# A change to a kernel

A Trainium2 kernel in raw Bass. Each change is traced through the code before it is run; then its result is given, and at the end why.

## The inputs

From the reference program:

~~~python
D_MODEL = 1024
BATCH = 1
SEQ = 256
DEPTH = 1
N_MEM = 256
D_MIX = D_MODEL
D_MLSTM = D_MIX // 2
N_MLSTM_HEADS = 4
MLSTM_HEAD_DIM = D_MLSTM // N_MLSTM_HEADS
MLSTM_CHUNK = 128
CONV_WIDTH = 5
D_GMLP = D_MIX - D_MLSTM
N_GMLP_GROUPS = 4
GMLP_GROUP_DIM = D_GMLP // N_GMLP_GROUPS
GMLP_CHUNK = 128
N_GATES = 4 * N_MLSTM_HEADS
PROJ_COLS = 4 * D_MLSTM + N_GATES + 2 * D_GMLP
N_XATTN_HEADS = 4
XATTN_HEAD_DIM = D_MODEL // N_XATTN_HEADS
N_EXPERT_GROUPS = 4
EXPERTS_PER_GROUP = 8
N_EXPERTS = N_EXPERT_GROUPS * EXPERTS_PER_GROUP
TOP_K_IN_GROUP = 2
D_EXPERT = D_MODEL // 2
MOE_BLOCK = 128
RMS_EPS = 1e-6
LN_EPS = 1e-5
NEG_INIT = -1e30
DEPTH_2 = 2
N_BRANCHES = 3
NORM_EPS = 1e-6
D_HYENA = 512
HYENA_EMB_DIM = 33
HYENA_FILTER_ORDER = 64
HYENA_FAST_DECAY_PCT = 0.3
HYENA_SLOW_DECAY_PCT = 1.5
HYENA_DECAY_TARGET = 1e-2
GLA_HEADS = 4
GLA_KEY_DIM = 512
GLA_VALUE_DIM = 512
GLA_HEAD_K = GLA_KEY_DIM // GLA_HEADS
GLA_HEAD_V = GLA_VALUE_DIM // GLA_HEADS
GLA_CHUNK = 64
def setup_inputs(seed=0):
    out = dict(first_inputs(seed))
    for name, value in second_inputs(seed + 1).items():
        if name != "x":
            out[name + "_2"] = value
    return out
def setup_inputs(seed=0):
    import zlib
    import numpy as np
    out = dict(_drawn_inputs(seed))
    spreads = {}
    factors = {'conv_b': 4.993, 'b_rg': 8.0, 'ln_v_b': 5.698}
    for name, (base, spread) in spreads.items():
        noise = np.random.default_rng([zlib.crc32(name.encode()), seed]).standard_normal(out[name].shape)
        drawn = base * np.exp(spread * noise) if base else spread * noise
        out[name] = jnp.asarray(drawn.astype(out[name].dtype))
    for name, factor in factors.items():
        out[name] = (out[name] * factor).astype(out[name].dtype)
    return out
~~~

## The kernel

This version passes the check below. Parts that the changes do not touch are left out, as marked.

~~~python
import concourse.bass as bass
from concourse import mybir
import contextlib
import numpy as np
F32 = mybir.dt.float32
F32R = mybir.dt.float32r
BF16 = mybir.dt.bfloat16
I32 = mybir.dt.int32
ALU = mybir.AluOpType
ACT = mybir.ActivationFunctionType
AX = mybir.AxisListType
T = 256
# ... lines 13 to 16 left out
U_MOE = 33
GROUPS = 16
UNITS_PER_GROUP = 12
U_B2 = U_MOE + GROUPS * UNITS_PER_GROUP
# ... lines 21 to 27 left out
N_UNITS = U_B2 + (2 * L_CHUNKS + 1) // 2
# ... lines 29 to 48 left out
def constants():
    s = np.arange(128)[:, None]
    t = np.arange(128)[None, :]
    c = np.zeros((128, N_CON), np.float32)
    def put(name, a):
        c[:a.shape[0], CON[name]:CON[name] + a.shape[1]] = a
    put("ident", (s == t).astype(np.float32))
    put("ones", np.ones((128, 128), np.float32))
    put("le", (s <= t).astype(np.float32))
    put("ge", (s >= t).astype(np.float32))
    put("lt", (s < t).astype(np.float32))
    put("mf", np.where(s <= t, 0.0, NEG).astype(np.float32))
    put("mb", np.where(s >= t, 0.0, NEG).astype(np.float32))
    oh = np.zeros((4, 4, 128), np.float32)
# ... lines 63 to 65 left out
    put("iota", np.broadcast_to(np.arange(64, dtype=np.float32)[None], (128, 64)))
    le = (s <= t).astype(np.float32)
    cf = np.concatenate([le - le[:, 63:64], le[:, 63:64], 1.0 - le[:, 63:64]], axis=1)
    ge = (s >= t).astype(np.float32)
    cb = np.concatenate([ge - ge[:, 64:65], ge[:, 64:65], 1.0 - ge[:, 64:65]], axis=1)
    put("cf", cf.astype(np.float32))
    put("cb", cb.astype(np.float32))
    m1 = np.ones((128, 128), np.float32)
# ... lines 74 to 76 left out
    put("m2", np.concatenate([(s > t).astype(np.float32)[:64, :64]] * 2, axis=0))
    edge = np.ones((4, 16), np.float32)
# ... lines 79 to 83 left out
    put("lrone", ((s == 16) | (s == 48)).astype(np.float32))
    put("edge", np.broadcast_to(edge.reshape(1, 64), (128, 64)))
    return c
def dft_tables():
    s = np.arange(256, dtype=np.float64)[:, None]
    w = 2.0 * np.pi * (np.arange(256, dtype=np.float64)[None, :] + 0.5) / 512.0
    a = s * w
    out = np.zeros((128, 4, 2, 256), np.float32)
    out[:, 0] = np.cos(a).reshape(2, 128, 256).transpose(1, 0, 2)
    out[:, 1] = np.sin(a).reshape(2, 128, 256).transpose(1, 0, 2)
    out[:, 2] = (np.cos(a).T / 256.0).reshape(2, 128, 256).transpose(1, 0, 2)
    out[:, 3] = (np.sin(a).T / 256.0).reshape(2, 128, 256).transpose(1, 0, 2)
    return out.reshape(128, 2048)
def filter_tables():
    L = T
    t = np.linspace(0.0, 1.0, L, dtype=np.float32)[:, None]
    w = (2.0 * np.pi * np.arange(L, dtype=np.float32)[:, None] / L).astype(np.float32)
    f = np.linspace(1e-4, 15, 16, dtype=np.float32)[None, :]
    ang = (f * w).astype(np.float32)
    z = np.concatenate([t, np.cos(ang), -np.sin(ang)], axis=-1).astype(np.float32)
    mx, mn = np.log(1e-2) / 0.3, np.log(1e-2) / 1.5
    deltas = np.linspace(mn, mx, 512, dtype=np.float32)
    decay = np.exp(-t * np.abs(deltas)).astype(np.float32)
    return np.ascontiguousarray(z.T), np.ascontiguousarray(decay.reshape(2, 128, 512).transpose(1, 0, 2).reshape(128, 1024))
class Signal:
    def __init__(self, nc, name, step=1):
        self.sem, self.step, self.n, self.at, self.known = nc.alloc_semaphore(name), step, 0, {}, False
    def up(self, *event):
        self.n += self.step
        if event:
            assert self.at.setdefault(event, self.n) == self.n, (self.sem.name, event)
        return self.sem, self.step
# ... lines 116 to 121 left out
class Port:
    def __init__(self, engine=None):
        self.engine, self.met, self.chunk = engine, {}, 0
    def wait_ge(self, sem, value):
        if self.met.get(sem.name, 0) < value:
            self.met[sem.name] = value
            if self.engine:
                self.engine.wait_ge(sem, value)
    def then_inc(self, sem, step):
        return self
    def matmul(self, *a, **k):
        return self.engine.matmul(*a, **k) if self.engine else self
# ... lines 134 to 161 left out
    def dma_start(self, *a):
        return self.engine.dma_start(*a) if self.engine else self
# ... lines 164 to 180 left out
BASE = 16896
R = 7
NH = 6
LAHEAD = 4
CAP = 64
WARM = 12
B2 = 2 * U_B2
MAGIC = 1.5 * 2.0 ** 23
C1, C2 = 6.28125, float(np.float32(2 * np.pi - 6.28125))
C3 = float(np.float32(2 * np.pi - 6.28125 - np.float64(np.float32(C2))))
PI_LO = float(np.nextafter(np.float32(np.pi), np.float32(0)))
SC = 128 ** -0.5
XS = 256 ** -0.5
CON_WIDTH = {"iota": 64, "onehot": 512, "cf": 130, "cb": 130, "m2": 64, "edge": 64, "lrone": 1}
LOW_ON_POOL = {1, 3} | {B2 + l * L_CHUNKS + L_AT[n] + i for l, n, i in
                        ((0, "v", 0), (0, "v", 3), (0, "g", 0), (0, "g", 2),
# ... lines 197 to 205 stand in the diff
    home = {u: u % R for u in range(U_MOE)}
    home.update(FIRST_HOMES)
    follow, u = {}, max(FIRST_HOMES) + 1
    for v in range(U_MOE, U_B2):
        slot = home[v]
        if u < LAST_UNIT.get(slot, N_UNITS):
            home[u] = slot
            follow[v] = u
            u += 1
    assert u == U_B2 + R
    for u in range(u, N_UNITS):
        home[u] = home[u - R]
    return home, follow
class Region:
    def __init__(self, nc, start, end):
        self.nc, self.o, self.end = nc, start, end
    def __call__(self, name, shape, dt=F32, keep=True):
        n = 2 if dt == BF16 else 4
        for w in shape[1:]:
            n *= w
        t = self.nc.alloc_sbuf_tensor_at(name, shape, dt, offset=self.o)
        if keep:
            self.o += (n + 31) // 32 * 32
        assert self.o <= self.end, (name, self.o, self.end)
        return t
class Memory:
    def __init__(self, nc):
        def at(name, shape, off, dt=F32):
            return nc.alloc_sbuf_tensor_at(name, shape, dt, offset=off)
        fix = Region(nc, BASE, 229344)
# ... lines 236 to 238 left out
        LA_AT = fix.o
# ... lines 240 to 253 left out
        self.RING = fix("RING", [128, R, 2048], keep=False)
        self.RINGL = fix("RINGL", [128, R, 2048], F32R)
        Z, ZEND = fix.o, fix.end
        self.P = [nc.alloc_psum_tensor(f"P{i}", [128, 512], F32) for i in range(8)]
        z = Region(nc, Z, ZEND)
        self.KT = z("KT", [128, 8, 256])
        self.MEM = z("MEM", [128, 2, 1024], keep=False)
# ... lines 261 to 272 left out
        self.GV = z("GV", [128, 2, 512], keep=False)
# ... lines 274 to 289 left out
        WF_AT = Z + 34816
        WR_AT = WF_AT + 16384
        assert WR_AT + 8192 <= K1_AT - 8192
        z = Region(nc, Z, K1_AT - 8192)
        XT_AT = z.o
        self.XT = z("XT", [128, 2, 8, 256])
        self.ST = z("ST", [128, 2, 2, 256], F32R)
        GS_AT = z.o
        self.GS = z("GS", [128, 512])
        self.HT = z("HT", [128, 4, 128])
        self.YSH = z("YSH", [128, 1024], F32R)
        self.SS = z("SS", [128, 2, 256], F32R)
        self.SW = z("SW", [128, 2, 256])
        self.RS = z("RS", [128, 7, 64])
        self.MB = z("MB", [128, 2, 32], BF16)
        self.YSL = at("YSL", [128, 1024], CONS_AT + 4 * CON["le"], F32R)
        assert CON["le"] + 1024 <= CON["iota"]
        assert z.o <= WF_AT
# ... lines 308 to 320 stand in the diff
        self.WR = zr("WR", [128, 8, 40])
        self.WRH = zr("WRH", [128, 8, 40], F32R)
        self.WRL = zr("WRL", [128, 8, 40], F32R)
        self.LGT = zr("LGT", [40, 256])
        self.LG = zr("LG", [128, 2, 40])
        self.BRB = zr("BRB", [128, 40])
        self.BRD = zr("BRD", [40, 40])
        self.LTB = zr("LTB", [128, 128], BF16)
        self.ONB = zr("ONB", [128, 128], BF16)
        self.RXH = at("RXH", [128, 4, 256], Z + 16384, F32R)
        self.RXL = at("RXL", [128, 4, 256], Z + 28672, F32R)
        self.RUH = at("RUH", [128, 4, 256], Z, F32R)
        self.RUL = at("RUL", [128, 4, 256], Z + 4096, F32R)
        self.RT = at("RT", [128, 5, 80], Z + 16384)
        self.NHI = at("NHI", [128, 2, 1024], HB_AT, F32R)
        self.NLO = at("NLO", [128, 2, 1024], LB_AT, F32R)
        self.XN2 = at("XN2", [128, 2, 1024], WF_AT + 4096)
        self.H32 = at("H32", [128, 8, 256], XT_AT)
        self.WF = at("WF", [128, 4, 1024], WF_AT + 4096)
        assert WF_AT + 4096 + 16384 <= K1_AT - 8192
        self.GF = at("GF", [128, 2, 512], GS_AT)
        self.HTF = at("HTF", [128, 4, 256], GS_AT + 4096)
# ... lines 343 to 348 stand in the diff
        b2 = Region(nc, Z, K1_AT)
        self.MG = b2("MG", [128, 2, 1024])
        self.GSB = b2("GSB", [128, 2, 512])
        self.X0 = b2("X0", [128, 4, 256])
        self.ZV = b2("ZV", [128, 4, 256])
        self.QPC = b2("QPC", [128, 2, 260])
        self.CVT = b2("CVT", [128, 2, 256])
        QT_AT = b2.o
        self.QT = b2("QT", [128, 4, 256])
        KT_AT = b2.o
        self.KTT = b2("KTT", [128, 4, 256])
        VV_AT = b2.o
        self.VV = b2("VV", [128, 2, 512])
        LAB_AT = b2.o
        self.LAB = b2("LAB", [128, 2, 2, 512])
        QE_AT = b2.o
        self.QE = b2("QE", [128, 2, 2, 130])
        self.KE = b2("KE", [128, 2, 2, 128])
# ... lines 367 to 374 left out
        self.PW = b2("PW", [128, 4, 128], keep=False)
# ... lines 376 to 391 left out
        assert SM_AT + 8192 <= K1_AT
# ... lines 393 to 407 left out
        for name, off in (("ek1", K1_AT), ("ef2", WF_AT + 8192), ("ef1", WF_AT), ("ewr", WR_AT), ("egs", Z + 20480),
                          ("ez", K1_AT - 8192), ("ext", Z + 8192), ("eha", HA_AT), ("ela", LA_AT), ("ew0", WH_AT),
                          ("ew1", WH_AT + 8192), ("ew2", WH_AT + 16384)):
# ... lines 411 to 445 left out
def spread(ap, *shape):
    return ap.unsqueeze(len(ap.shape)).broadcast_to(list(shape))
# ... lines 448 to 450 left out
class Signals:
    def __init__(self, nc):
        self.every = []
        def signal(name, step=1):
            self.every.append(Signal(nc, name, step))
            return self.every[-1]
        self.stream = signal("stream")
        self.unit = signal("unit")
        self.turned = signal("turned")
        self.turn = signal("turn")
        self.product = signal("product")
# ... lines 462 to 477 left out
        self.scale = signal("scale")
        self.norm_lo = signal("norm_lo")
        self.act_lo = signal("act_lo")
        self.drain = signal("drain")
        self.vec = signal("vec")
        self.conv = signal("conv")
        self.count = signal("count")
        self.resid = signal("resid")
        self.merged = signal("merged")
        self.gen_v = signal("gen_v")
        self.lo_p = signal("lo_p")
        self.cleared_p = signal("cleared_p")
        self.gained = signal("gained")
        self.pooled = signal("pooled")
        self.waved = signal("waved")
        self.landed = {name: signal(f"landed_{name}", 16) for name in (*range(R), *EXTRA)}
# ... lines 494 to 502 stand in the diff
        return self.lo_p if c in LOW_ON_POOL else self.lo
    def counted(self):
        for sig in self.every:
            sig.known, sig.total, sig.n = True, sig.n, 0
def fetch(e, m, s, A, u):
    e.dma_start(m.slot[m.home[u]], A["ws"][u]).then_inc(*s.landed[m.home[u]].up(u))
def hi_half(e, m, s, c):
    e.wait_ge(*s.landed[m.home[c // 2]][c // 2])
    if c >= B2 + NH or NH <= c < B2:
        e.wait_ge(*s.stream[c - NH])
    elif c >= B2:
        slot = f"ew{(c - B2) // 2}"
        e.wait_ge(*s.unit[max(u for u in range(U_MOE, U_B2) if m.home[u] == slot)])
    e.activation(m.hi(c), m.raw(c), ACT.Copy).then_inc(*s.hi.up(c))
def hi_halves(e, m, s, first, end):
# ... lines 518 to 526 left out
def square(e, m, s, x, column, scale, *event, width=512):
    n = s.square.n
    e.wait_ge(s.square.sem, n - 1)
    e.activation(m.JNK[:, n % 2 if n > 1 else 0, 0:width], x, ACT.Square, bias=0.0, scale=scale,
# ... lines 531 to 561 left out
def rstd_diagonal(e, m, s, tag, t, before=None):
# ... lines 563 to 883 left out
def scalar_mixer(e, m, s):
# ... lines 885 to 905 left out
    for kind in range(4):
        e.activation((m.IG if kind < 2 else m.FG)[:, kind % 2, :], m.P[m.bank[4]][32 * kind:32 * kind + 4, 0:256],
                     ACT.Identity, bias=m.par("gate_b", p=4, p0=32 * kind), scale=1.0).then_inc(*s.evac.up("gate", kind))
# ... lines 909 to 943 left out
    e.activation(rt, rt, ACT.Ln, bias=1.0).then_inc(*s.func.up("log f"))
# ... lines 945 to 953 left out
    for d in range(2):
        ta, tb = slice(d * 128, d * 128 + 128), slice((1 - d) * 128, (1 - d) * 128 + 128)
        e.activation(m.KWR[:, d, :], m.IG[:, d, ta], ACT.Exp, bias=at_end(m.NC[0:4, :, :], d, d)).then_inc(*s.func.up("kwr", d))
        e.activation(m.SI[:, d, :], m.NC[0:4, d, tb], ACT.Exp, bias=m.SM[0:4, 16 + d:17 + d]).then_inc(*s.func.up("si", d))
# ... lines 958 to 1043 left out
def scalar_conv_in(e, m, s, i):
# ... lines 1045 to 1050 left out
    e.activation(m.QK[:, i, :], bank[:, 0:256], ACT.Identity, bias=m.par("conv_b", i),
# ... lines 1052 to 1340 left out
def sync_attend(e, m, s, A):
# ... lines 1342 to 1345 left out
    e.dma_start(m.WR[:, :, :], A["wr"]).then_inc(*s.wr_in.up(0))
    for u in range(30, U_MOE):
# ... lines 1348 to 1374 left out
def tensor_attend(e, m, s):
# ... lines 1376 to 1380 left out
    b = m.next_bank("bias")
    e.wait_ge(*s.vec["bias diagonal"])
    for sig, event in m.free[b]:
        e.wait_ge(*sig[event])
    e.matmul(m.P[b][:, 0:40], m.con("ones", p=40), m.BRD[:, :], start=True, stop=True).then_inc(*s.product.up("bias"))
    m.free[b] = [(s.drain, ("bias",))]
# ... lines 1387 to 1489 left out
def scalar_att_exp(e, m, s, h):
# ... lines 1491 to 1494 left out
    for t in range(2):
        p = e.activation(m.PX[:, h % 2, t, :], m.P[4 + h % 2][:, t * 256:(t + 1) * 256], ACT.Exp, bias=sm[:, 2 + t:3 + t],
# ... lines 1497 to 1503 left out
def vector_attend(e, m, s):
# ... lines 1505 to 1507 left out
    e.tensor_scalar(m.BRD[:, :], m.con("ident", 0, 40, p=40), m.par("br", p=40), None,
                    ALU.mult).then_inc(*s.vec.up("bias diagonal"))
# ... lines 1510 to 1512 left out
    e.wait_ge(*s.product["bias"])
    e.tensor_copy(m.BRB[:, :], m.P[m.bank["bias"]][:, 0:40]).then_inc(*s.drain.up("bias"))
    lo_halves(e, m, s, 53, 55)
    for h in range(4):
        if h == 3:
            e.wait_ge(*s.wr_in[0])
# ... lines 1519 to 1615 left out
def tensor_route(e, m, s):
    b = m.next_bank("logits")
    assert b != 1
# ... lines 1619 to 1694 left out
def numbered(e, m, s, rest, tag):
    shape = list(rest.shape)
    io = m.con("iota", 0, shape[2]).unsqueeze(1).broadcast_to(shape)
# ... lines 1698 to 1702 left out
def one_hot(e, m, s, rest, index, hot, tag):
    shape = list(rest.shape)
    io = m.con("iota", 0, shape[2]).unsqueeze(1).broadcast_to(shape)
# ... lines 1706 to 1711 left out
def vector_route(e, m, s):
# ... lines 1713 to 1718 left out
    e.wait_ge(*s.drain["bias"])
# ... lines 1720 to 1766 left out
def vector_route_weights(e, m, s):
# ... lines 1768 to 1779 left out
    e.reciprocal(pt, pt).then_inc(*s.vec.up("group weight"))
    e.wait_ge(*s.func["expert exp"])
    e.tensor_scalar(w1, qd, 1.0, None, ALU.add).then_inc(*s.vec.up("w1 under"))
    e.wait_ge(*s.vec["w1 under"])
    e.reciprocal(w1, w1).then_inc(*s.vec.up("w1 over"))
    e.wait_ge(*s.vec["w1 over"])
    e.tensor_tensor(w1, w1, pt, ALU.mult).then_inc(*s.vec.up("w1"))
    e.wait_ge(*s.vec["w1"])
    e.tensor_tensor(w2, w1, qd, ALU.mult).then_inc(*s.vec.up("w2"))
    e.wait_ge(*s.vec["w2"])
    for t in range(2):
        e.tensor_scalar(weights[:, t, :], one[:, t, :], w1[:, t:t + 1], None, ALU.mult).then_inc(*s.vec.up("weight 1", t))
        e.wait_ge(*s.vec["weight 1", t])
        e.scalar_tensor_tensor(weights[:, t, :], two[:, t, :], w2[:, t:t + 1], weights[:, t, :], ALU.mult,
                               ALU.add).then_inc(*s.vec.up("weight", t))
    e.wait_ge(*s.vec["weight", 1])
# ... lines 1796 to 1802 stand in the diff
FILTER_SINE = ((6,), (14,), (), ())
def filter_steps(steps, g):
    n = g - FILTER_FIRST
    return [(n // 4, i) for i in steps[n % 4]] if 0 <= n < 8 else []
def gather_steps(g):
    G = g // 2 + 1
    return [(G, i) for i in ((4, 5) if g % 2 else (2, 3))] if G < GROUPS // 2 else []
def turn_steps(g):
    G = 0 if g == 0 else g // 2 + 1
    return [(G, 7), (G, 8)] if (g == 0 or g % 2) and G < GROUPS // 2 else []
ALL_PARTS = ((0, 0), (0, 1), (1, 0), (1, 1))
def combine_parts(g, late):
    if g == 0 or g == GROUPS - 1:
        return ()
    if g == GROUPS - 2:
        return ALL_PARTS[2:] if late else ALL_PARTS[:2]
    return ALL_PARTS if late else ()
def sync_experts(e, m, s, A):
    e.wait_ge(*s.product["places"])
    e.wait_ge(*s.vec["places"])
    fetch(e, m, s, A, 51)
    for v in range(U_MOE, U_B2):
        if v == first_unit(14):
            watch_count(e, m, s)
        if v == first_unit(15):
            sync_general(e, m, s, A)
# ... lines 1829 to 1852 stand in the diff
        if g == GROUPS - 2:
            watch_count(e, m, s)
        for which in range(2):
            for kp in range(4):
                tensor_products(e, m, s, g, which, kp)
        for G, step in gather_steps(g):
            tensor_prepare(e, m, s, G, step)
        for t, n in combine_parts(g, False):
            tensor_combine_part(e, m, s, g - 1, t, n)
        b = m.next_misc(("hidden", g))
        e.wait_ge(*s.drain["hidden", g])
        for sig, event in m.free[b]:
            e.wait_ge(*sig[event])
        for k in range(4):
            p = e.transpose(m.P[b][:, k * 128:(k + 1) * 128], m.GS[:, k * 128:(k + 1) * 128], m.con("ident"))
        p.then_inc(*s.turn.up("hidden", g))
# ... lines 1869 to 1927 left out
def tensor_products(e, m, s, g, which, kp):
    G, r, u = g // 2, (g // 2) % 2, first_unit(g) + 4 * which + kp
# ... lines 1930 to 1940 left out
    p.then_inc(*s.unit.up(u))
    if kp == 3:
        m.free[which] = [(s.drain, ("hidden", g))] if which else [(s.evac, ("silu", g))]
def tensor_down(e, m, s, g, k):
    u = first_unit(g) + 8 + k
# ... lines 1946 to 1954 left out
    p.then_inc(*s.unit.up(u))
# ... lines 1956 to 1958 left out
    for t in range(2):
        for n in range(2):
            tensor_combine_part(e, m, s, g, t, n)
def tensor_combine_part(e, m, s, g, t, n):
    b = m.next_misc(("combined", g, t, n))
    place = m.ST[:, (g // 2) % 2, g % 2, t * 128:(t + 1) * 128]
    e.wait_ge(*s.drain["places", g // 2, g % 2])
    e.wait_ge(*s.evac["y", g, n])
    for sig, event in m.free[b]:
        e.wait_ge(*sig[event])
    e.matmul(m.P[b][:, :], place, m.YSH[:, n * 512:(n + 1) * 512], start=True, stop=False)
    e.wait_ge(*s.drain["y", g, n])
    e.matmul(m.P[b][:, :], place, m.YSL[:, n * 512:(n + 1) * 512], start=False,
             stop=True).then_inc(*s.combined.up(g, t, n))
    m.free[b] = [(s.drain, ("moe", g, t, n))]
def tensor_filter(e, m, s, l, i):
# ... lines 1975 to 1995 stand in the diff
                 stop=True).then_inc(*s.product.up("taps", l, t, n))
        m.free[b] = [(s.drain, ("taps", l, t, n))]
    if 22 <= i < 26:
# ... lines 1999 to 2005 stand in the diff
            p = e.matmul(m.P[b][:, :], m.TF[:, kind, t, h * 128:(h + 1) * 128], m.HF[:, kind, t, :], start=t == 0,
# ... lines 2007 to 2019 stand in the diff
        e.activation(m.GS[:, :], m.P[0][:, :], ACT.Silu).then_inc(*s.evac.up("silu", g))
        e.wait_ge(*s.turn["hidden", g])
        if g:
            e.wait_ge(*s.unit[first_unit(g) - 1])
        e.activation(m.HT[:, :, :], m.P[m.bank["hidden", g]][:, :].rearrange("p (k s) -> p k s", k=4),
                     ACT.Copy).then_inc(*s.evac.up("hidden", g))
        for G, step in turn_steps(g):
            scalar_prepare(e, m, s, G, step)
        for l, i in filter_steps(FILTER_PRODUCTS, g):
            scalar_filter(e, m, s, l, i)
        e.wait_ge(*s.unit[first_unit(g) + 11])
        if g:
            e.wait_ge(*s.combined[g - 1, 1, 1])
        e.wait_ge(*s.evac["weights", g // 2, g % 2])
        for n in range(2):
            e.activation(m.YSH[:, n * 512:(n + 1) * 512], m.P[2 + n][:, :], ACT.Copy,
                         scale=slot_weight(m, g)).then_inc(*s.evac.up("y", g, n))
        if g == GROUPS - 2:
            scalar_general(e, m, s)
def slot_weight(m, g):
    c = 184 + 2 * ((g // 2) % 2) + g % 2
    return m.SM[:, c:c + 1]
def scalar_prepare(e, m, s, G, step):
    h = step - 7
    e.wait_ge(*s.turn["swt", G, h])
    e.wait_ge(*s.square.now)
    if G:
        e.wait_ge(*s.evac["weights", G - 1, h])
    if G > 1:
        e.wait_ge(*s.drain["y", 2 * G - 4 + h, 1])
    e.activation(m.JNK[:, h, 0:256], m.P[m.bank["swt", G, h]][:, 0:256], ACT.Copy,
                 accum_out=slot_weight(m, 2 * G + h)).then_inc(*s.evac.up("weights", G, h))
def scalar_filter(e, m, s, l, i):
    if i in (6, 14):
        e.wait_ge(*s.vec["sine", l, i - 6])
        e.activation(m.FA[:, :], m.FA[:, :], ACT.Sin).then_inc(*s.func.up("sine", l, i - 6))
# ... lines 2056 to 2062 stand in the diff
    watch_count(e, m, s)
    gpsimd_general(e, m, s)
    e.wait_ge(*s.evac["filter", 0, 1, 1])
    e.wait_ge(*s.combined[GROUPS - 2, 1, 1])
    e.tensor_copy(m.K0[:, :, :, :], m.K0W[:, :, :, :]).then_inc(*s.gained.up("filter"))
def vector_experts(e, m, s):
    vector_prepare(e, m, s, 0, 1)
    vector_norm_rest(e, m, s, 1)
    for k in range(8):
        e.wait_ge(*s.gathered[(0, 3) if k == 7 else ("first", k)])
        e.tensor_scalar(m.XT[:, 0, k, :], first_part(m, k), m.par("g_moe", k), None, ALU.mult).then_inc(*s.drain.up(*first_event(k)))
    most = route_row(m, 6, 1)
    e.tensor_reduce(most, m.P[1][:, 192:224], AX.X, ALU.max).then_inc(*s.count.up("most"))
    e.wait_ge(*s.count["most"])
    e.tensor_copy(m.CNT[:, 0:1], most).then_inc(*s.count.up("ready"))
    vector_route_weights(e, m, s)
    vector_prepare(e, m, s, 0, 6)
    vector_prepare(e, m, s, 1, 1)
    for g in range(GROUPS):
# ... lines 2082 to 2089 left out
        e.wait_ge(*s.unit[first_unit(g) + 7])
# ... lines 2091 to 2101 left out
        e.wait_ge(*s.unit[first_unit(g) + 11])
# ... lines 2103 to 2112 left out
def vector_prepare(e, m, s, G, step):
    pair = slice(4 * G, 4 * G + 4)
    if step == 1:
# ... lines 2116 to 2119 left out
        for t in range(2):
            p = e.tensor_tensor(m.SS[:, t, :].rearrange("p (e c) -> p e c", e=4),
                                m.con("iota").unsqueeze(1).broadcast_to([128, 4, 64]),
                                spread(route_32(m, 1)[:, t, pair], 128, 4, 64), ALU.is_equal)
        p.then_inc(*s.vec.up("slots", G))
    if step in (2, 3, 4, 5):
        q = step - 2
        e.wait_ge(*s.gathered[G, q])
        if G > 1:
            e.wait_ge(*s.unit[first_unit(2 * G - 3) + 7])
        if G % 2:
            e.wait_ge(*s.unit[39])
# ... lines 2132 to 2157 left out
def vector_filter(e, m, s, l, i):
    if 0 <= i < 7 or 8 <= i < 15:
# ... lines 2160 to 2162 left out
        if j == 0:
            e.wait_ge(*s.product["sine", l, first])
            if l:
                e.wait_ge(*s.product["filter", 0, 1, 1])
            e.tensor_scalar(m.FA[:, :], m.P[m.bank["sine", l, first]][0:64, 0:256], hp(2 if first else 0),
                            hp(3 if first else 1), ALU.add, ALU.mult).then_inc(*s.drain.up("sine", l, first))
        if j == 1:
            e.wait_ge(*s.drain["sine", l, first])
            e.tensor_scalar(m.FB[:, :], m.FA[:, :], 1.0 / (2 * np.pi), MAGIC, ALU.mult,
                            ALU.add).then_inc(*s.vec.up("turns", l, first))
        if j == 2:
            e.wait_ge(*s.vec["turns", l, first])
            e.tensor_scalar(m.FB[:, :], m.FB[:, :], -MAGIC, None, ALU.add).then_inc(*s.vec.up("reduce", l, first, 2))
        if 3 <= j < 6:
            e.wait_ge(*s.vec["reduce", l, first, j - 1])
            e.scalar_tensor_tensor(m.FA[:, :], m.FB[:, :], -(C1, C2, C3)[j - 3], m.FA[:, :], ALU.mult,
                                   ALU.add).then_inc(*s.vec.up("reduce", l, first, j))
        if j == 6:
            e.wait_ge(*s.vec["reduce", l, first, 5])
            e.tensor_scalar(m.FA[:, :], m.FA[:, :], PI_LO, -PI_LO, ALU.min, ALU.max).then_inc(*s.vec.up("sine", l, first))
# ... lines 2183 to 2189 stand in the diff
        t = i - 20
# ... lines 2191 to 2197 stand in the diff
            e.wait_ge(*s.vec["even", l, 0])
        e.tensor_tensor(m.XTMP[:, :], m.HF[:, 0, t, :], m.HF[:, 1, t, :], ALU.add)
        e.tensor_tensor(m.HF[:, 1, t, :], m.HF[:, 0, t, :], m.HF[:, 1, t, :], ALU.subtract).then_inc(*s.vec.up("odd", l, t))
        e.wait_ge(*s.vec["odd", l, t])
        e.tensor_copy(m.HF[:, 0, t, :], m.XTMP[:, :]).then_inc(*(s.vec.up("even", l, t)))
def watch_count(e, m, s):
    e.wait_ge(*s.count["ready"])
    e.watch(m.CNT[0:1, 0:1])
def sync_general(e, m, s, A):
    with e.overflow(0):
        e.wait_ge(*s.combined[GROUPS - 2, 1, 1])
        e.wait_ge(*s.evac["filter", 1, 1, 1])
        e.wait_ge(*s.gen_a["rows"])
        for ex in range(32):
            u = U_MOE + (ex // 2) * UNITS_PER_GROUP
            parts = A["ws"][u:u + 12].rearrange("k p (e c) -> p k e c", e=2)[:, :, ex % 2, :]
# ... lines 2214 to 2268 left out
def vector_general(e, m, s):
    with e.overflow(0):
        e.wait_ge(*s.combined[GROUPS - 2, 1, 1])
        e.wait_ge(*s.evac["filter", 1, 1, 1])
# ... lines 2273 to 2318 left out
def sync_layer(e, m, s, A, l):
    first = lambda name, i=0: chunk_of(l, name, i) // 2
    start = U_B2 if l == 0 else first("v")
    e.wait_ge(*(s.stream[chunk_of(0, "ffn", 61)] if l else s.unit[U_B2 - 1]))
# ... lines 2323 to 2326 left out
    e.dma_start(m.TAB[:, :, :, :], A["dft"]).then_inc(*s.tab_in.up(l))
# ... lines 2328 to 2502 left out
def tensor_decay(e, m, s, l, t):
    for d in range(2):
# ... lines 2505 to 2509 left out
        e.matmul(m.P[b][:, :], m.LRT[32 * d:32 * d + 17, t * 128:(t + 1) * 128], m.W2A[32 * d:32 * d + 17, :], start=True,
                 stop=True).then_inc(*s.product.up("decay", l, t, d))
        m.free[b] = [(s.drain, ("decay", l, t, d))]
def tensor_gla_sums(e, m, s, l, h):
    for d in range(2):
# ... lines 2515 to 2517 left out
        for t in range(2):
            e.wait_ge(*s.vec["log decay", l, t])
# ... lines 2520 to 2661 left out
def scalar_layer(e, m, s, l):
    mix, ffn = f"mix{l}", f"ffn{l}"
    chunk = lambda name, i=0: chunk_of(l, name, i)
    before = (l - 1, 1)
# ... lines 2666 to 2696 left out
    if l == 0:
        e.wait_ge(*s.gained["filter"])
# ... lines 2699 to 2721 left out
    e.activation(m.LRT[:, :], m.P[m.bank[c]][:, 0:256], ACT.Identity, bias=m.con("lrone"),
# ... lines 2723 to 2730 left out
    for t in range(2):
        v = m.LAB[:, t, :, :]
        e.wait_ge(*s.drain["decay", l, t, 1])
        e.activation(v, v, ACT.Exp, scale=-1.0).then_inc(*s.func.up("exp decay", l, t))
        e.wait_ge(*s.func["exp decay", l, t])
        e.activation(v, v, ACT.Ln, bias=1.0).then_inc(*s.func.up("log decay", l, t))
# ... lines 2737 to 2824 left out
    for i in range(22):
# ... lines 2826 to 2839 left out
        e.activation(m.CVT[:, r, :], m.P[m.bank[c]][:, 0:256], ACT.Identity, bias=m.par(f"fcb{l}", i),
# ... lines 2841 to 2890 left out
def scalar_hyena(e, m, s, l, i):
# ... lines 2892 to 2901 left out
    e.activation(hyena_part(m, i), bank[:, 0:256], ACT.Identity, bias=m.par(f"hcb{l}", i),
# ... lines 2903 to 2906 left out
    before = {"pb": None, "gb": "pb", "hb": "gb"}[which]
# ... lines 2908 to 2931 left out
def gpsimd_layer(e, m, s, l):
    low = [c for c in sorted(LOW_ON_POOL) if chunk_of(l, "v") <= c < chunk_of(l, "ffn")]
    tail = [c for c in sorted(LOW_ON_POOL) if c >= chunk_of(1, "v") and c < chunk_of(1, "g")] if l == 0 else []
    e.wait_ge(*(s.stream[chunk_of(0, "ffn", 61)] if l else s.unit[U_B2 - 1]))
# ... lines 2936 to 3012 left out
def vector_layer(e, m, s, l):
# ... lines 3014 to 3058 left out
    for t in range(2):
        e.wait_ge(*s.func["log decay", l, t])
        e.tensor_scalar(m.LAB[:, t, :, :], m.LAB[:, t, :, :], -1.0 / 16.0, -1.0, ALU.mult,
                        ALU.max).then_inc(*s.vec.up("log decay", l, t))
# ... lines 3063 to 3159 left out
def vector_final_norm(e, m, s):
# ... lines 3161 to 3171 left out
    for n in range(2):
        for t in range(2):
            x = m.X[:, t, n * 512:(n + 1) * 512]
            e.wait_ge(*s.g_final_in[0])
# ... lines 3176 to 3182 left out
def vector_decay(e, m, s, l, t):
    for d in range(2):
        e.wait_ge(*s.product["decay", l, t, d])
        e.wait_ge(*s.vec["pooled", l, 3])
        e.tensor_scalar(m.LAB[:, t, d, :], m.P[4 + 2 * t + d][:, :], -20.0, None, ALU.max).then_inc(*s.drain.up("decay", l, t, d))
# ... lines 3188 to 3222 left out
def vector_gla_weights(e, m, s, l, h):
# ... lines 3224 to 3226 left out
    e.tensor_tensor(m.ATT[:, :, :], sv[:, :, 0:128], m.con("m1").unsqueeze(1).broadcast_to([128, 2, 128]), ALU.mult)
    e.tensor_tensor(m.AT2[:, :, :], sv[:, :, 128:192], m.con("m2").unsqueeze(1).broadcast_to([128, 2, 64]),
# ... lines 3229 to 3240 left out
        product = m.P[m.bank[chunks[0], t]][:, :]
# ... lines 3242 to 3253 left out
def vector_spectrum(e, m, s, l, h):
# ... lines 3255 to 3257 left out
    if l == 0:
        e.wait_ge(*s.gained["filter"])
# ... lines 3260 to 3263 left out
    e.tensor_tensor(m.TMP[:, 0, :], zs, KF[:, 1, h, :], ALU.mult).then_inc(*s.vec.up("spectrum", l, h))
    e.tensor_tensor(m.YY[:, 1, h, :], zs, KF[:, 0, h, :], ALU.mult).then_inc(*s.drain.up("spectrum", l, h, 1))
    e.tensor_tensor(m.TMP[:, 1, :], zr, KF[:, 1, h, :], ALU.mult).then_inc(*s.drain.up("spectrum", l, h, 0))
def sync_program(e, m, s, A):
    sync_start(e, m, s, A)
    sync_attend(e, m, s, A)
    sync_experts(e, m, s, A)
    sync_layer(e, m, s, A, 0)
    sync_layer(e, m, s, A, 1)
    sync_end(e, m, s, A)
def tensor_program(e, m, s):
    m.begin()
    tensor_mixer(e, m, s)
    tensor_attend(e, m, s)
    tensor_route(e, m, s)
    tensor_experts(e, m, s)
# ... lines 3280 to 3290 stand in the diff
def vector_program(e, m, s):
    vector_mixer(e, m, s)
    vector_attend(e, m, s)
    vector_route(e, m, s)
    vector_experts(e, m, s)
    vector_between(e, m, s)
    vector_layer(e, m, s, 0)
    vector_layer(e, m, s, 1)
def gpsimd_program(e, m, s):
    gpsimd_start(e, m, s)
    gpsimd_mixer(e, m, s)
    gpsimd_experts(e, m, s)
    gpsimd_between(e, m, s)
    gpsimd_layer(e, m, s, 0)
    gpsimd_layer(e, m, s, 1)
# ... lines 3306 to 3312 stand in the diff
    s.counted()
    with nc.Block() as block:
        @block.sync
        def _(e):
# ... lines 3317 to 3323 stand in the diff
        @block.gpsimd
        def _(e):
            gpsimd_program(Port(e), m, s)
        @block.tensor
        def _(e):
            tensor_program(Port(e), m, s)
    assert all(sig.n == sig.total for sig in s.every)
def host_arrays(I):
    ws = np.zeros((N_UNITS, 128, 2048), np.float32)
    flat = ws.reshape(N_UNITS, 128, 2, 1024)
    def put(c, a):
        flat[c // 2, :, c % 2, :] = a.reshape(128, 1024)
    def kt(w):
        return w.reshape(-1, 128, w.shape[1]).transpose(1, 0, 2)
    def t_cols(c, w, col, n):
        for i in range(n):
# ... lines 3340 to 3344 left out
    w, kvx = I["w_in"][0], I["w_kv_x"][0]
    gates = np.zeros((1024, 128), np.float32)
# ... lines 3347 to 3358 left out
    for h in range(2):
        n_cols(31 + 4 * h, kvx, 1024 + 512 * h)
        n_cols(39 + 4 * h, I["w_out"][0], 512 * h, (2, 3, 0, 1))
        n_cols(57 + 4 * h, I["w_o_x"][0], 512 * h)
    t_cols(47, kvx, 768, 2)
    t_cols(49, I["w_q_x"][0], 0, 8)
    for g in range(GROUPS):
        u = U_MOE + g * UNITS_PER_GROUP
        for m, name in enumerate(("w_gate", "w_up")):
            a = I[name][0][2 * g:2 * g + 2].reshape(2, 4, 2, 128, 512)
            ws[u + 4 * m:u + 4 * m + 4] = a.transpose(1, 3, 0, 2, 4).reshape(4, 128, 2048)
        a = I["w_down"][0][2 * g:2 * g + 2].reshape(2, 4, 128, 1024)
        ws[u + 8:u + 12] = a.transpose(1, 2, 0, 3).reshape(4, 128, 2048)
    for l in range(2):
        c0 = 2 * U_B2 + l * L_CHUNKS
        at = lambda n: c0 + L_AT[n]
        w2 = I["w_in_2"][l]
# ... lines 3376 to 3381 left out
        lr = np.zeros((1024, 128), np.float32)
# ... lines 3383 to 3386 left out
        for b, (n, src) in enumerate((("pb", "pool"), ("gb", "gla"), ("hb", "hyena"))):
            gate0 = 4128 + 1024 * {"hyena": 0, "gla": 1, "pool": 2}[src]
            br = I[f"w_br_{src}_2"][l]
# ... lines 3390 to 3392 left out
        for h in range(2):
            n_cols(at("wo") + 4 * h, I["w_out_2"][l], 512 * h)
        up, dn = I["ffn_w_up_2"][l], kt(I["ffn_w_down_2"][l])
# ... lines 3396 to 3409 left out
    gw2 = np.zeros((2, 49, 512), np.float32)
    for l in range(2):
        for d in range(2):
            gw2[l, 32 * d:32 * d + 16] = I["gla_gate_w2_2"][l, d]
            gw2[l, 32 * d + 16] = I["gla_gate_b_2"][l, d]
    par = np.zeros((128, N_PAR), np.float32)
    def vec(name, v):
        v = v.reshape(-1, 128).T if v.size >= 128 else v.reshape(-1, 1)
        par[:v.shape[0], PAR[name]:PAR[name] + v.shape[1]] = v
    for n in ("g_mix", "g_mem", "g_xattn", "g_moe", "g_head", "conv_w", "conv_b"):
        vec(n, I[n][0])
    for i, kind in enumerate((0, 2, 1, 3)):
        par[32 * i:32 * i + 4, PAR["gate_b"]] = I["gate_b"][0][4 * kind:4 * kind + 4]
    par[0:40, PAR["br"]] = np.concatenate([I["b_rg"][0], np.full(4, NEG, np.float32), I["b_re"][0]])
    vec("gfin", I["g_final"])
    for l in range(2):
        vec(f"mix_pre{l}", I["norm_mix_pre_2"][l])
        vec(f"ffn_pre{l}", I["norm_ffn_pre_2"][l])
        vec(f"hcw{l}", I["hy_conv_w_2"][l])
        vec(f"hcb{l}", I["hy_conv_b_2"][l])
        for i, n in enumerate(("b1", "freq1", "b2", "freq2")):
            par[0:64, PAR[f"hf{l}"] + i] = I[f"hy_filt_{n}_2"][l]
        vec(f"gla_norm{l}", I["gla_norm_2"][l])
# ... lines 3433 to 3438 stand in the diff
        "w_sT": I["w_s"][0].transpose(2, 0, 1),
# ... lines 3440 to 3447 stand in the diff
    import numpy as _np
    import concourse.bacc as _bacc
    from concourse import mybir as _mybir
    from concourse.bass_utils import run_bass_kernel_spmd as _run
    nc = _bacc.Bacc("TRN2", target_bir_lowering=False, num_devices=1)
    arrays, args = {}, {}
    for name, a in host_arrays({k: _np.asarray(v) for k, v in inputs.items()}).items():
        arrays[f"in_{name}_dram"] = a
        args[name] = nc.dram_tensor(f"in_{name}_dram", a.shape, _mybir.dt.from_np(a.dtype), kind="ExternalInput").ap()
    args["out"] = nc.dram_tensor("out_0_dram", (1, 256, 1024), _mybir.dt.float32, kind="ExternalOutput").ap()
    program(nc, args)
    r = _run(nc, [arrays], core_ids=[0])
    return r.results[0]["out_0_dram"]
~~~

## The check

Each version is built for the chip and then run in the instruction-level simulator with its race detector on. The run must end, and the outputs must be finite and agree with the reference within bounds. A version can fail by a data race, a semaphore race, a deadlock, NaN or inf, wrong values, a read of memory that it has not written, or a refusal by the build. The simulator fills memory that was never written with NaN and refuses most reads of bytes that still belong to an earlier tile.

## Change 1, to the kernel above

~~~diff
--- before.py
+++ after.py
@@ -197,9 +197,9 @@
                          (1, "v", 0), (1, "v", 1), (1, "v", 3), (1, "g", 0), (1, "g", 2),
                          (0, "ffn", 12), (1, "ffn", 12))}
 EXTRA = ("ek1", "egs", "ez", "ef2", "ef1", "ext", "eha", "ela", "ew0", "ew1", "ew2", "ewr")
-ONCE = U_MOE + 12
-LAST_UNIT = {"egs": ONCE, "ext": ONCE, "ef1": U_MOE + 28, "ef2": U_MOE + 28, "eha": U_MOE + 28, "ela": U_MOE + 28,
-             "ewr": U_MOE + 28, "ek1": U_MOE + 6 * UNITS_PER_GROUP, "ez": U_B2, "ew0": U_B2, "ew1": U_B2, "ew2": U_B2}
+ONCE, TABLES_FREE, K1_FREE = U_MOE + 12, U_MOE + 5 * UNITS_PER_GROUP, U_MOE + 13 * UNITS_PER_GROUP
+LAST_UNIT = {"egs": ONCE, "ext": ONCE, "ef1": TABLES_FREE, "ef2": TABLES_FREE, "eha": TABLES_FREE, "ela": TABLES_FREE,
+             "ewr": TABLES_FREE, "ek1": K1_FREE, "ez": U_B2, "ew0": U_B2, "ew1": U_B2, "ew2": U_B2}
 FIRST_HOMES = {33: "ek1", 34: "egs", 35: "ez", 36: "ef2", 37: "ef1", 38: 5, 40: 6, 41: "eha", 42: "ela", 43: 0, 39: "ext",
                44: 1, 45: "ew0", 46: 2, 47: 3, 48: 4, 49: "ew1", 50: "ew2", 51: "ewr"}
 def homes():
@@ -308,13 +308,10 @@
         z.o = WF_AT
         self.GF2 = z("GF2", [128, 1024], keep=False)
         self.HF = z("HF", [128, 2, 2, 512])
-        self.HBI = z("HBI", [1, 512])
         self.XTMP = z("XTMP", [128, 512])
-        self.W3 = z("W3", [64, 1024])
-        assert z.o == WR_AT
-        self.ZP = z("ZP", [33, 256])
-        self.W1 = z("W1", [33, 64])
-        self.W2 = z("W2", [64, 64])
+        self.FW = z("FW", [64, 2048])
+        self.W3, self.HBI, self.ZP = self.FW[:, 0:1024], self.FW[0:1, 1024:1536], self.FW[0:33, 1536:1792]
+        self.W1, self.W2 = (self.FW[0:n, c:c + 128].rearrange("p (l n) -> p l n", l=2) for n, c in ((33, 1792), (64, 1920)))
         self.FA = z("FA", [64, 256])
         self.FB = z("FB", [64, 256])
         zr = Region(nc, WR_AT, z.end)
@@ -343,6 +340,7 @@
         self.K0W = at("K0W", [128, 2, 2, 512], HA_AT)
         self.K0 = at("K0", [128, 2, 2, 512], HB_AT)
         z = Region(nc, LA_AT, LA_AT + 8192)
+        self.TABLES = z("TABLES", [128, 2048], keep=False)
         self.TF = z("TF", [128, 2, 2, 256])
         self.DEC = z("DEC", [128, 2, 512])
         self.K1 = at("K1", [128, 2, 2, 512], K1_AT)
@@ -494,9 +492,7 @@
         self.x_in, self.x1_in, self.ident_in, self.par_in = (signal(n, 16) for n in ("x_in", "x1_in", "ident_in", "par_in"))
         self.mem0_in, self.mem1_in, self.con_in = (signal(n, 16) for n in ("mem0_in", "mem1_in", "con_in"))
         self.ln_g_in, self.ln_b_in, self.b_s_in, self.w_s_in = (signal(n, 16) for n in ("ln_g_in", "ln_b_in", "b_s_in", "w_s_in"))
-        self.wr_in, self.dft_in, self.decay_in = (signal(n, 16) for n in ("wr_in", "dft_in", "decay_in"))
-        self.g_final_in, self.zpos_in, self.hbias_in = (signal(n, 16) for n in ("g_final_in", "zpos_in", "hbias_in"))
-        self.hw1_in, self.hw2_in, self.hw3_in = (signal(n, 16) for n in ("hw1_in", "hw2_in", "hw3_in"))
+        self.wr_in, self.tables_in, self.fw_in, self.g_final_in = (signal(n, 16) for n in ("wr_in", "tables_in", "fw_in", "g_final_in"))
         self.gw2_in, self.pool_w_in, self.tab_in = (signal(n, 16) for n in ("gw2_in", "pool_w_in", "tab_in"))
         self.gain_in, self.gen_in, self.out = (signal(n, 16) for n in ("gain_in", "gen_in", "out"))
     def lo_of(self, c):
@@ -1796,7 +1792,7 @@
     e.scalar_tensor_tensor(route_32(m, 2), route_32(m, 1), float(CAP), weights, ALU.is_ge, ALU.mult).then_inc(*s.vec.up("left over"))
 def first_unit(g):
     return U_MOE + g * UNITS_PER_GROUP
-FILTER_FIRST = 4
+FILTER_FIRST = 7
 FILTER_PRODUCTS = ((0,), (8,), (16, 17, 18, 19), (22, 23, 24, 25))
 FILTER_LATE = ((0,), (8,), (16, 17, 18, 19), ())
 FILTER_EARLY = ((1, 2, 3, 4, 5, 6), (9, 10, 11, 12, 13, 14), (20, 21), ())
@@ -1829,24 +1825,7 @@
         if v in m.follow:
             e.wait_ge(*s.unit[v])
             fetch(e, m, s, A, m.follow[v])
-        if v == first_unit(3):
-            sync_tables(e, m, s, A)
-            sync_filter(e, m, s, A, 0)
-        if v == first_unit(8):
-            sync_filter(e, m, s, A, 1)
     e.dma_start(m.GF2[:, :], A["g_final"].partition_broadcast(128)).then_inc(*s.g_final_in.up(0))
-def sync_tables(e, m, s, A):
-    e.wait_ge(*s.unit[60])
-    e.dma_start(m.TF[:, :, :, :], A["dft"][:, 0:1024]).then_inc(*s.dft_in.up(0))
-    e.dma_start(m.DEC[:, :, :], A["decay"]).then_inc(*s.decay_in.up(0))
-    e.dma_start(m.ZP[:, :], A["zpos"]).then_inc(*s.zpos_in.up(0))
-def sync_filter(e, m, s, A, l):
-    if l:
-        e.wait_ge(*s.product["filter", 0, 1, 1])
-    e.dma_start(m.W1[:, :], A["hw1"][l]).then_inc(*s.hw1_in.up(l))
-    e.dma_start(m.W2[:, :], A["hw2"][l]).then_inc(*s.hw2_in.up(l))
-    e.dma_start(m.W3[:, :], A["hw3"][l]).then_inc(*s.hw3_in.up(l))
-    e.dma_start(m.HBI[:, :], A["hbias"][l].unsqueeze(0)).then_inc(*s.hbias_in.up(l))
 def tensor_experts(e, m, s):
     tensor_gather_first(e, m, s)
     for g in range(GROUPS):
@@ -1975,21 +1954,20 @@
     if i in (0, 8):
         b = m.next_misc(("sine", l, i))
         if i == 0:
-            e.wait_ge(*s.hw1_in[l])
-            e.wait_ge(*s.zpos_in[0])
+            e.wait_ge(*s.fw_in[0])
         else:
-            e.wait_ge(*s.hw2_in[l])
+            e.wait_ge(*s.fw_in[0])
             e.wait_ge(*s.func["sine", l, 0])
         for sig, event in m.free[b]:
             e.wait_ge(*sig[event])
         x, w = (m.ZP, m.W1) if i == 0 else (m.FA, m.W2)
-        e.matmul(m.P[b][0:64, 0:256], w[:, :], x[:, :], start=True, stop=True).then_inc(*s.product.up("sine", l, i))
+        e.matmul(m.P[b][0:64, 0:256], w[:, l, :], x[:, :], start=True, stop=True).then_inc(*s.product.up("sine", l, i))
         m.free[b] = [(s.drain, ("sine", l, i))]
     if 16 <= i < 20:
         t, n = (i - 16) // 2, i % 2
         b = m.next_misc(("filter", l, t, n))
         e.wait_ge(*s.func["sine", l, 8])
-        e.wait_ge(*s.hw3_in[l])
+        e.wait_ge(*s.fw_in[l])
         for sig, event in m.free[b]:
             e.wait_ge(*sig[event])
         e.matmul(m.P[b][:, :], m.FA[:, t * 128:(t + 1) * 128], m.W3[:, n * 512:(n + 1) * 512], start=True,
@@ -1999,7 +1977,7 @@
         kind, h = (i - 22) // 2, i % 2
         b = m.next_misc(("spectrum", l, kind, h))
         e.wait_ge(*s.vec["even", l, 1])
-        e.wait_ge(*s.dft_in[0])
+        e.wait_ge(*s.tables_in[0])
         for sig, event in m.free[b]:
             e.wait_ge(*sig[event])
         for t in range(2):
@@ -2007,13 +1985,25 @@
                          stop=t == 1)
         p.then_inc(*s.product.up("filter", l, kind, h))
         m.free[b] = [(s.evac, ("filter", l, kind, h))]
-def scalar_experts(e, m, s):
+def scalar_tables(e, m, s, A):
+    e.wait_ge(*s.unit[TABLES_FREE - 1])
+    e.dma_start(m.TABLES[:, :], A["ftabs"]).then_inc(*s.tables_in.up(0))
+    e.dma_start(m.FW[:, :], A["fw"][0]).then_inc(*s.fw_in.up(0))
+def scalar_filter_weights(e, m, s, A):
+    e.wait_ge(*s.product["filter", 0, 1, 1])
+    e.wait_ge(*s.vec["bias", 0])
+    e.dma_start(m.FW[:, 0:1536], A["fw"][1][:, 0:1536]).then_inc(*s.fw_in.up(1))
+def scalar_experts(e, m, s, A):
     e.preload_act_table_set("silu_and_others")
     for g in range(GROUPS):
         if g == GROUPS - 2:
             watch_count(e, m, s)
         for l, i in filter_steps(FILTER_SINE, g - 1):
             scalar_filter(e, m, s, l, i)
+        if g == FILTER_FIRST - 1:
+            scalar_tables(e, m, s, A)
+        if g == FILTER_FIRST + 4:
+            scalar_filter_weights(e, m, s, A)
         e.wait_ge(*s.unit[first_unit(g) + 3])
         if g:
             e.wait_ge(*s.turn["hidden", g - 1])
@@ -2056,7 +2046,7 @@
     if 22 <= i < 26:
         kind, h = (i - 22) // 2, i % 2
         e.wait_ge(*s.product["filter", l, kind, h])
-        e.wait_ge(*s.unit[first_unit(7)])
+        e.wait_ge(*s.unit[(K1_FREE if l else TABLES_FREE) - 1])
         e.activation((m.K1 if l else m.K0W)[:, kind, h, :], m.P[m.bank["spectrum", l, kind, h]][:, :],
                      ACT.Copy).then_inc(*s.evac.up("filter", l, kind, h))
 def gpsimd_experts(e, m, s):
@@ -2183,7 +2173,7 @@
     if 16 <= i < 20:
         t, n = (i - 16) // 2, i % 2
         e.wait_ge(*s.product["taps", l, t, n])
-        e.wait_ge(*s.decay_in[0])
+        e.wait_ge(*s.tables_in[0])
         e.tensor_tensor(m.HF[:, n, t, :], m.P[m.bank["filter", l, t, n]][:, :], m.DEC[:, t, :],
                         ALU.mult).then_inc(*s.drain.up("taps", l, t, n))
     if i in (20, 21):
@@ -2191,7 +2181,7 @@
         if t == 0:
             e.wait_ge(*s.drain["taps", l, 1, 1])
             e.memset(m.HF[0:1, 1, 0, :], 0.0).then_inc(*s.vec.up("no tap", l))
-            e.wait_ge(*s.hbias_in[l])
+            e.wait_ge(*s.fw_in[l])
             e.tensor_tensor(m.HF[0:1, 0, 0, :], m.HF[0:1, 0, 0, :], m.HBI[:, :], ALU.add).then_inc(*s.vec.up("bias", l))
             e.wait_ge(*s.vec["bias", l])
         else:
@@ -3280,11 +3270,11 @@
     tensor_between(e, m, s)
     tensor_layer(e, m, s, 0)
     tensor_layer(e, m, s, 1)
-def scalar_program(e, m, s):
+def scalar_program(e, m, s, A):
     scalar_mixer(e, m, s)
     scalar_attend(e, m, s)
     scalar_route(e, m, s)
-    scalar_experts(e, m, s)
+    scalar_experts(e, m, s, A)
     scalar_between(e, m, s)
     scalar_layer(e, m, s, 0)
     scalar_layer(e, m, s, 1)
@@ -3306,7 +3296,7 @@
 def program(nc, A):
     m, s = Memory(nc), Signals(nc)
     tensor_program(Port(), m, s)
-    scalar_program(Port(), m, s)
+    scalar_program(Port(), m, s, A)
     vector_program(Port(), m, s)
     gpsimd_program(Port(), m, s)
     sync_program(Port(), m, s, A)
@@ -3317,7 +3307,7 @@
             sync_program(Port(e), m, s, A)
         @block.scalar
         def _(e):
-            scalar_program(Port(e), m, s)
+            scalar_program(Port(e), m, s, A)
         @block.vector
         def _(e):
             vector_program(Port(e), m, s)
@@ -3433,6 +3423,13 @@
         vec(f"pool_s{l}", I["pool_scale_2"][l])
         vec(f"fcw{l}", I["ffn_conv_w_2"][l])
         vec(f"fcb{l}", I["ffn_conv_b_2"][l])
+    dft, (zpos, decay) = dft_tables(), filter_tables()
+    fw = np.zeros((2, 64, 2048), np.float32)
+    fw[:, :, 0:1024], fw[:, 0, 1024:1536] = I["hy_filt_w3_2"], I["hy_bias_2"]
+    fw[:, 0:33, 1536:1792] = zpos
+    for l in range(2):
+        fw[:, 0:33, 1792 + 64 * l:1856 + 64 * l] = I["hy_filt_w1_2"][l]
+        fw[:, :, 1920 + 64 * l:1984 + 64 * l] = I["hy_filt_w2_2"][l]
     out = {
         "x": I["x"][0].reshape(2, 128, 1024), "mem": I["mem"][0].reshape(2, 128, 1024), "ws": ws, "par": par,
         "con": constants(), "ln_g": I["ln_v_g"][0], "ln_b": I["ln_v_b"][0], "b_s": I["b_s"],
@@ -3440,8 +3437,7 @@
         "wr": kt(np.concatenate([I["w_rg"][0], np.zeros((1024, 4), np.float32), I["w_re"][0]], axis=1)),
         "gw2": gw2, "pool_w": I["pool_w_2"].transpose(0, 2, 1, 3), "g_final": I["g_final"],
         "post": np.stack([I["norm_mix_post_2"], I["norm_ffn_post_2"]], axis=1),
-        "dft": dft_tables(), "decay": filter_tables()[1], "zpos": filter_tables()[0],
-        "hw1": I["hy_filt_w1_2"], "hw2": I["hy_filt_w2_2"], "hw3": I["hy_filt_w3_2"], "hbias": I["hy_bias_2"],
+        "dft": dft, "ftabs": np.concatenate([dft[:, 0:1024], decay], axis=1), "fw": fw,
     }
     return {k: np.ascontiguousarray(v) for k, v in out.items()}
 def kernel(**inputs):
~~~

### Trace

1. Hunks in order.
- Slot lifetimes: TABLES_FREE = 33+60 = 93 and K1_FREE = 33+156 = 189 replace 61 and 105.
- Memory: HBI, W3, ZP, W1 and W2 become views of FW [64,2048]. XTMP, FA and FB move.
- TABLES [128,2048] is laid over TF and DEC at LA_AT.
- Signals: seven become tables_in and fw_in.
- FILTER_FIRST goes from 4 to 7.
- The sync loads are removed. Scalar issues them at g=6 and g=11.
- The tensor and vector waits are renamed, and W1 and W2 take index l.
- The K0W/K1 evacuation waits on unit 92 or 188.
- scalar_program takes A. The host builds ftabs and fw.

2. Does `assert u == U_B2 + R` hold? U_B2 = 33+192 = 225 and u starts at 52. The loop has 192 trips. egs and ext are skipped at v=34 and v=39, since 52 and later exceed 45. Each of the 12 extra slots is skipped exactly once, because it gets no later unit. So 180 trips assign a unit, 52+180 = 232 = 225+7, and the assert holds. Units 225 to 231 lie in ring slots, each once: a ring slot's second such unit would need a v of at least 225. `home[u - R]` is therefore well formed.

3. Layout in bytes from WF_AT. HF is 0..8192, XTMP 8192..10240, FW 10240..18432, FA up to 19456 and FB up to 20480. The region ends at K1_AT-8192, and `assert WR_AT + 8192 <= K1_AT - 8192` leaves at least 24576, so it fits. FW lies over ef2 and ewr, and FA and FB lie in ewr. HF lies in ef1. TABLES is 8192 bytes, exactly the LA region, with TF in columns 0..1023 and DEC in 1024..2047.

4. Could a weight unit still be live under these? The slots ef1, ef2, eha, ela and ewr accept only u < 93, so their last possible unit is 92. scalar_tables does `e.wait_ge(*s.unit[TABLES_FREE - 1])`, which is unit 92. Matmuls complete in program order, so all readers up to 92 are finished, and each of them had waited for its landing. Both DMAs follow that wait. FA is first written by vector after the product "sine", which follows fw_in[0], hence after unit 92. HF and XTMP are later still. The routing tensors in the WR area were already displaced by unit 51, whose fetch waits on the places events.

5. K0W in eha is written after unit 92. K1 in ek1 is written after unit 188, and ek1 accepts u < 189. The K1 evacuation is at n=7, g=14, where group 12 (177..188) is long past, so the wait cannot stall the cycle.

6. Host contents against the views. fw[:, :, 0:1024] takes (2,64,1024), and row 0 of columns 1024:1536 takes (2,512). ZP takes [33,256] at 1536:1792. W1 for layer l is 1792+64l..1856+64l, and W2 is 1920+64l..1984+64l, ending at 2048. The view `rearrange("p (l n) -> p l n", l=2)` on 128 columns gives [33,2,64] and [64,2,64], and `w[:, l, :]` picks the same columns. At i=8, x is FA [64,256] and K is 64; at i=0, K is 33 on both sides. ftabs is dft columns 0:1024 (cos and sin) followed by decay, matching TF and DEC. The DMA fills all 64 rows of FW, so no NaN byte is read. HBI and HF[0:1] both start at partition 0, so the operands share a quadrant.

7. Reload of layer 1. At g=11 scalar waits on `product["filter", 0, 1, 1]` and `vec["bias", 0]`, then writes columns 0:1536. The readers of W3 are the layer 0 taps matmuls, issued earlier on tensor than that product. The reader of HBI is the bias add. Both are covered. ZP, W1 and W2 in columns 1536.. are not rewritten, so a concurrent layer 1 sine matmul touches other bytes. It also needs only fw_in[0], because both layers' W1 and W2 came with the first load.

8. Semaphore fw_in goes 16, then 32. Could the second DMA fill the count of a wait for 16? The Trainium skill's DMA page warns of two in-flight DMAs sharing a semaphore. Here the first had fully landed before tensor's sine matmul, and the second is issued only behind products that followed it. Vector's wait for 16 comes before its bias 0, which scalar awaits before issuing. So no wait is ambiguous. tables_in has one increment event.

9. Does scalar block itself at g=11? The scalar filter step at g=10 (n=3, i=22..25) has already waited for `product["filter", 0, 1, 1]`, and that product required vec "even" 0,1, which follows bias 0. Both waits are already satisfiable. At g=6 unit 92 belongs to group 4, already passed. Tensor's i=0 at g=7 waits on a load issued at scalar g=6, and scalar needs only g=6 products after it.

10. Moving the filter to groups 7..14 meets the end of the experts. Scalar does i=22..25 of layer 1 within g=14, before `if g == GROUPS - 2: scalar_general`. The general branch in the printed sync and vector code waits on evac filter 1,1,1 before reusing WF_AT+4096.., and that evacuation follows the last HF, XTMP, FW and TF use. Steps on g-1 reach at most g=15. The exact tensor and vector placement in group 14, next to the split combine_parts, stands in omitted lines. A wrong nesting there could stall, but no printed line shows one.

11. GF2 shares WF_AT..+4096 with HF, and its DMA is issued by sync after the loop. Filter products now run at g=14 instead of g=11; is the DMA still later? In the tail 11 slots remain (seven ring, ez, ew0..2), so units 214..224 hold each once, and the seven ring ones are in `follow`. Sync's last `wait_ge(*s.unit[v])` therefore has v at least 220, in group 15. Tensor's group 14 filter matmuls precede it and complete in order. HF's vector writes precede those matmuls. The overlap closes.

12. The removed sync waits (unit 60, product filter) guarded only the removed loads. The wait lists of all consumers were converted: zpos/hw1, hw2, hw3, dft, decay and hbias. `Port.dma_start` serves scalar, and HWDGE on ACT is a legal issuer. "dft" stays in the host dictionary for the TAB load.

13. Weighing: no certain fault was found. The riskiest new access is the scalar rewrite of FW[:, 0:1536], closed by the two waits in scalar_filter_weights; GF2 over HF comes next, closed by the group 15 unit wait. The remaining doubt is the unseen group 14 ordering. The forecast is a pass.

Verdict before the run: it passes the check (chance of passing: 85 in 100).

### Result

The version read memory that it had not written, or went out of bounds.

~~~text
RuntimeError: Attempt to read data for sbuf tensor DEC_134 (id: 91) accessed memory that's potentially conflicting with
  - TABLES_132 (line 226, 
~~~

## Trying a fix

The message, cut after "(line 226, ", says that a read of DEC_134 (id 91) met bytes that may belong to TABLES_132. Line 226, printed beside TABLES, is the `alloc_sbuf_tensor_at` line of `Region`. The added `keep=False` line allocates TABLES at LA_AT, and TF and DEC are then allocated as separate tensors over its 8192 bytes. `scalar_tables` fills the range through TABLES; vector's taps step later reads `m.DEC[:, t, :]`. The semaphore order is right, but the bytes belong to TABLES, not DEC. TF carries the same slip, read later by the spectrum matmuls. A repair must read through the tensor that the DMA wrote, as the FW views already do. Making both names views keeps the single load and every reader.

~~~diff
--- before.py
+++ after.py
@@ -341,7 +341,7 @@
         self.K0 = at("K0", [128, 2, 2, 512], HB_AT)
         z = Region(nc, LA_AT, LA_AT + 8192)
-        self.TABLES = z("TABLES", [128, 2048], keep=False)
-        self.TF = z("TF", [128, 2, 2, 256])
-        self.DEC = z("DEC", [128, 2, 512])
+        self.TABLES = z("TABLES", [128, 2048])
+        self.TF = self.TABLES[:, 0:1024].rearrange("p (k t n) -> p k t n", k=2, t=2)
+        self.DEC = self.TABLES[:, 1024:2048].rearrange("p (t n) -> p t n", t=2)
         self.K1 = at("K1", [128, 2, 2, 512], K1_AT)
         b2 = Region(nc, Z, K1_AT)
~~~

Both readers now name the tensor that the DMA fills, so the refusal should go for DEC and for TF. TF takes 2 x 2 x 256 columns and DEC 2 x 512, in the host's order, and the region still ends at LA_AT + 8192. The remaining risks are the three-way split in `rearrange` and a fault that the stop hid, in the layer 1 reload or the filter's later groups. The waits traced for both look sound, so a pass is likely. Chance of passing: 86 in 100.

The patched version passed the check.

The run confirms the ownership conflict on DEC. TF was mended in the same patch, so no run tested its half alone. The readers use the same bytes behind the same waits, so the patch quiets the check and leaves the program as it was. It gives up nothing of the change: the single load on scalar stays. The patched version was not run on a chip.

## Why change 1 failed

The deciding rule comes from the check's text and its refusal: most reads must go through the tensor that holds the bytes, even where the addresses agree.

Before the change, separate DMAs wrote `m.TF` and `m.DEC` themselves, so each reader named the tensor that its own load had filled.

A chip would not be harmed by this. The data is in place, and the wait for the full 16 covers its landing, as the Trainium skill's DMA page states. That is settled by reasoning, not run on a chip.

The trace in hindsight. Step 3 stopped short. It observed "TABLES is 8192 bytes, exactly the LA region, with TF in columns 0..1023 and DEC in 1024..2047", which is true, but it closed on size and offsets alone. Step 6 added that ftabs is "matching TF and DEC", which shows that the contents and addresses agree but not that the simulator accepts the name. Step 12 counted the decay wait as converted without asking who writes DEC under that name.

The printed code had the contrast: W3, HBI, ZP, W1 and W2 are slices of `self.FW`, while TF and DEC stayed allocations of their own after the diff removed the DMAs that wrote them. The check's text had also announced such refusals.

Step 13 called the FW reload the riskiest access. It should have been the read of DEC. Steps 7 and 8 hold on the reload, and the patched version passed with it unchanged.

To carry over. Where bytes are written through one tensor and read through another name, as when several loads are merged into one DMA, check that each reader's operand is that tensor or a view of it. Most reads through a separate allocation at the same address, which did not itself write those bytes, are refused by this simulator even with the right bytes and waits.
